# A change to a kernel

A Trainium2 kernel in raw Bass. Each change is traced through the code before it is run; then its result is given, and at the end why.

## The inputs

From the reference program:

~~~python
D_MODEL = 1024
BATCH = 1
SEQ = 256
DEPTH = 1
EPS = 1e-6
CONV_WIDTH = D_MODEL
CONV_K = 3
GDN_HEADS = 8
GDN_DK = 128
GDN_DV = 128
GDN_CONV_K = 4
GDN_CHUNK = 64
GDN_QK = GDN_HEADS * GDN_DK
GDN_VW = GDN_HEADS * GDN_DV
D_FF = 256 * ((8 * D_MODEL // 3 + 255) // 256)
FFN_CONV_K = 3
IN_SPLITS = (CONV_WIDTH, CONV_WIDTH, CONV_WIDTH, GDN_QK, GDN_QK, GDN_VW, GDN_VW, GDN_HEADS, GDN_HEADS, D_MODEL, D_MODEL)
IN_WIDTH = sum(IN_SPLITS)
N_HEADS_A = 8
HEAD_DIM_A = 64
ROPE_DIM_A = HEAD_DIM_A // 4
NOPE_DIM_A = HEAD_DIM_A - ROPE_DIM_A
KV_RANK = 128
IDX_HEADS = 8
IDX_DIM = 32
IDX_ROPE_DIM = IDX_DIM // 4
TOPK_MAX = 256
N_HEADS_B = 8
HEAD_DIM_B = 64
WIDTH_A = N_HEADS_A * HEAD_DIM_A
WIDTH_B = N_HEADS_B * HEAD_DIM_B
MIX_WIDTH = WIDTH_A + WIDTH_B
Q_BLOCK = 128
ROPE_THETA = 500000.0
PEER_HEADS = 8
N_KEYS = 128
N_EXPERTS = N_KEYS * N_KEYS
PEER_KEY_DIM = 128
PEER_TOPK = 16
PEER_CHUNK = 128
IN_COLS = sum(IN_SIZES)
_drawn_inputs = setup_inputs
def setup_inputs(seed=0):
    out = dict(first_inputs(seed))
    for name, value in second_inputs(seed + 1).items():
        if name != "x":
            out[name + "_2"] = value
    return out
def setup_inputs(seed=0):
    import zlib
    import numpy as np
    out = dict(_drawn_inputs(seed))
    spreads = {}
    factors = {'gdn_norm_g': 5.913,
     'norm_ffn_g': 3.335,
     'g_mix_2': 2.732,
     'g_kv_2': 7.882,
     'g_out_a_2': 8.0,
     'g_out_b_2': 8.0,
     'g_ffn_2': 5.813}
    for name, (base, spread) in spreads.items():
        noise = np.random.default_rng([zlib.crc32(name.encode()), seed]).standard_normal(out[name].shape)
        drawn = base * np.exp(spread * noise) if base else spread * noise
        out[name] = jnp.asarray(drawn.astype(out[name].dtype))
    for name, factor in factors.items():
        out[name] = (out[name] * factor).astype(out[name].dtype)
    return out
~~~

## The kernel

This version passes the check below. Parts that the changes do not touch are left out, as marked.

~~~python
from contextlib import ExitStack
import numpy as np
import concourse.bass as bass
from concourse import mybir
F32 = mybir.dt.float32
U32 = mybir.dt.uint32
I32 = mybir.dt.int32
ALU = mybir.AluOpType
ACT = mybir.ActivationFunctionType
AX = mybir.AxisListType
P = 128
S = 256
NT = S // P
D = 1024
KT = D // P
H = 8
# ... lines 17 to 19 left out
TAKE, PK = 64, 16
THETA = 500000.0
TWO_PI = (6.28125, 0.0019350051879882812, 3.019915981956753e-07)
SLOTS, DIAGS, LAG, LEAD = 7, 8, 2, 2
FF = 2816
FT = FF // P
BANK = 512
# ... lines 27 to 31 left out
C_NEG = 2 * P
C_IOTA = C_NEG + NT * S
# ... lines 34 to 36 left out
C_END = C_HALF + 2
# ... lines 38 to 79 left out
SETS = NT * P
NS = 3
# ... lines 82 to 94 left out
class Chain:
    def __init__(self, eng, sem):
        self.eng, self.sem, self.n = eng, sem, 0
    def __call__(self, ins):
        ins.then_inc(self.sem, 1)
        self.n += 1
    def wait(self):
        self.eng.wait_ge(self.sem, self.n)
PAIR0 = 79
UNITS = 8
STEPS = 17
# ... lines 106 to 110 left out
def pair_table():
# ... lines 112 to 117 left out
    table, wide, at = {}, 4, PAIR0
    for name in names:
        if name == "|":
            wide = 2
            continue
        b = at % 4 if wide == 4 else len(table) % 2
# ... lines 124 to 134 left out
def slot_table():
    free, table, held, known = list(range(SLOTS)), [], {}, SLOTS
    for g in range(SETS):
# ... lines 138 to 142 left out
        turn, before = held.get(i, (0, None))
# ... lines 144 to 146 left out
GATHER = slot_table()
def weight_blocks(A):
    w_in = A["w_in"][0].rearrange("(k p) n -> p k n", p=P)
    at = {"bg": 0, "cg": 1024, "xv": 2048, "q": 3072, "k": 4096, "v": 5120, "z": 6144, "ga": 7184, "gb": 8208}
    out = []
    count = {}
    def add(name, src, k, n, signal, by):
        count[signal] = count.get(signal, 0) + by
        out.append((name, src, k, n, signal, count[signal]))
    def inp(name, half):
        c = at[name] + half * BANK
        add(name, w_in[:, :, c:c + BANK], KT, BANK, "pair_ready", 2)
    for name in ("q", "k", "v"):
        inp(name, 0), inp(name, 1)
    add("ab", w_in[:, :, 7168:7184], KT, 16, "ab_ready", 1)
    inp("z", 0), inp("z", 1)
    for half in range(2):
# ... lines 164 to 167 left out
    for name, w in (("wa", "w_a_out"), ("wb", "w_b_out"), ("wo", "w_o")):
        for half in range(2):
            src = A[w][0].rearrange("(k p) n -> p k n", p=P)[:, :, half * BANK:(half + 1) * BANK]
            add(name, src, KT, BANK, *(("wo_ready", 3 if half == 0 else 1) if name == "wo" else ("pair_ready", 2)))
    up = A["w_up"][0].rearrange("(k p) (g n) -> p k g n", p=P, g=2)
    down = A["w_down"][0].rearrange("(k p) n -> p k n", p=P)
    for m in range(UPS):
        if m in (0, UPS - 1):
            count["pair_ready"] += 9 if m else 4
        add("up", up[:, :, :, 2 * P * m:2 * P * (m + 1)], KT, 4 * P, "pair_ready", 2)
        if m % 2 == 0 and m >= 2:
            add("down", down[:, 2 * m - 4:2 * m, :], 4, D, "down_ready", 2)
    add("down", down[:, FT - 2:FT, :], 2, D, "down_ready", 0)
    w2 = A["w_in_2"][0].rearrange("(k p) n -> p k n", p=P)
# ... lines 182 to 188 left out
    for name, w in (("wout", "w_out_2"), ("wpq", "w_peer_q_2")):
        for half in range(2):
            src = A[w][0].rearrange("(k p) n -> p k n", p=P)[:, :, half * BANK:(half + 1) * BANK]
# ... lines 192 to 195 left out
PIECE_FROM += [(w, c, 256) for w in ("w_out_2", "w_peer_q_2") for c in range(0, D, 256)]
# ... lines 197 to 207 left out
def program(nc, A, out):
    ctx = ExitStack()
    with ctx:
        def sb(name, shape, dt=F32):
            return ctx.enter_context(nc.sbuf_tensor(name, shape, dt))
        def sem(name):
            return ctx.enter_context(nc.semaphore(name))
        cst = sb("cst", [P, C_END])
        vec = sb("vec", [P, VT * P])
        x = sb("x", [P, NT, D])
        xc = sb("xc", [P, D + NT * D])
        hT = sb("hT", [P, KT, S])
        wr = [sb(f"wr{i}", [P, KT * BANK]) for i in range(NS)]
        small = sb("small", [H, 6, S])
        gate_par = sb("gate_par", [H, 4])
        stat = sb("stat", [P, 48])
        ssum = sb("ssum", [P, 64])
        Gtok = sb("Gtok", [P, NT, 2 * H])
        kbs = sb("kbs", [P, H])
# ... lines 227 to 232 stand in the diff
        h2 = [psum[:, 4 * BANK:6 * BANK], psum[:, 2 * BANK:4 * BANK]]
        early = xc[:, 0:E_END]
        xn = xc[:, D:].rearrange("p (t d) -> p t d", t=NT)
        ident = cst[:, C_ID:C_ID + P]
        ones = cst[:, C_ONE:C_ONE + P]
        def region(kb, n):
# ... lines 239 to 252 left out
        DT, LT, X, XT, Vb = (heads16(62 + 8 * i) for i in range(5))
# ... lines 254 to 265 left out
        nfg = region(90, D)
        ada = [region(34 + 16 * i, 4096).rearrange("p (k n) -> p k n", k=KT) for i in range(2)]
        acc = region(66, 6 * D)
        csil = sb("csil", [P, KT])
        modc = sb("modc", [P, 2, KT])
        modb = region(34, 4 * D).rearrange("p (m n) -> p m n", m=4)
# ... lines 272 to 292 left out
        fbw = sb("fbw", [P, KT, H])
        posi = sb("posi", [P, NT], I32)
        trig = sb("trig", [P, 4, NT * 24])
        amax = sb("amax", [P, 32])
        iws = sb("iws", [P, NT, H])
        top8 = sb("top8", [P, 8])
# ... lines 299 to 301 left out
        gffn, gfin, keys = region(82, D), region(82, D), region(86, P)
        keysT = sb("keysT", [P, P])
        diag = region(90, DIAGS * P).rearrange("p (r c) -> p r c", r=DIAGS)
        cand = region(94, 2 * S).rearrange("p (h c) -> p h c", h=2)
        hot = region(96, 4 * S)
        top = region(100, 64).rearrange("p (g c) -> p g c", g=4)
        topf = region(100, 128)[:, 64:128].rearrange("p (g c) -> p g c", g=4)
        topi = arena[:, 100 * 256 + 128:100 * 256 + 192].bitcast(U32).rearrange("p (g c) -> p g c", g=4)
        best = region(100, 224)[:, 192:224]
        bpos = arena[:, 100 * 256 + 224:101 * 256].bitcast(U32)
        babu = arena[:, 101 * 256:101 * 256 + 64].bitcast(U32).rearrange("p (m c) -> p m c", m=2)
# ... lines 313 to 318 stand in the diff
        gated = region(66, 2 * BANK).rearrange("p (r n) -> p r n", r=2)
        spare = region(28, D)
        s = {n: sem(n) for n in SEMAPHORES}
        ada_in = [sem(f"ada_in{i}") for i in range(2)]
# ... lines 323 to 328 stand in the diff
        landed = [16 * sum(2 if b[0] in ("up", "ab") else 1 for b in blocks[i % NS:i + 1:NS]) for i in range(len(blocks))]
        def slot(i):
            k, n = blocks[i][2:4]
            return wr[i % NS][:, 0:k * n].rearrange("p (k n) -> p k n", k=k)
        ab = wr[6 % NS][:, 0:KT * (32 + H)].rearrange("p (k n) -> p k n", k=KT)
        pieces = [A[f"piece{j}"] for j in range(len(PIECE_FROM))]
        wpq0 = next(i for i, b in enumerate(blocks) if b[0] == "wpq")
        gring = [wr[(wpq0 + i // 2 - 1) % NS][:, (i % 2) * 2 * D:(i % 2 + 1) * 2 * D] for i in range(SLOTS - 1)]
        gring = [first_slot[:, :]] + gring
        gring += [xc[:, 0:2 * D]] + [region(kb0, 2 * D) for kb0 in (8, 19, 70, 50, 58)]
# ... lines 339 to 357 left out
        def _(sp):
            for t in range(NT):
                sp.dma_start(x[:, t, :], A["x"][0, t * P:(t + 1) * P, :]).then_inc(x0_in[t], 16)
            sp.dma_start(cst[:, 0:C_NEG], A["consts"][:, 0:C_NEG]).then_inc(s["const_in"], 16)
            def vector_rows(pieces, signal):
                for name, row, m, r0 in pieces:
                    flat = A[name]
                    while len(flat.shape) > 2:
                        flat = flat.rearrange("a b c -> (a b) c")
                    if len(flat.shape) == 1:
                        flat = flat.unsqueeze(0)
                    src = flat.rearrange("a (r c) -> (a r) c", c=P)
# ... lines 370 to 373 left out
            w_ada = A["w_ada_2"][0].rearrange("(k p) n -> p k n", p=P)
            for i, (name, src, k, cols, _, _) in enumerate(blocks):
# ... lines 376 to 385 left out
                elif name == "up":
# ... lines 387 to 391 left out
                if i == 1:
                    vector_rows(VEC_PIECES[VEC_FIRST:], "vec_in")
                    for j, par in enumerate(("gdn_A_log", "gdn_dt_bias")):
                        sp.dma_start(gate_par[:, j:j + 1], A[par].rearrange("a h -> h a")).then_inc(s["vec_in"], 16)
                    sp.dma_start(gate_par[:, 3:4], A["b_forget_2"].rearrange("a h -> h a")).then_inc(s["vec_in"], 16)
                    sp.dma_start(posi[:, :], A["positions_2"][0].rearrange("(t p) -> p t", p=P),
                                 allow_slow_non_contiguous=True).then_inc(s["vec_in"], 16)
                if i == 2:
                    sp.dma_start(cst[:, C_NEG:], A["consts"][:, C_NEG:C_END]).then_inc(s["const_rest"], 16)
                    sp.dma_start(early, A["consts"][:, C_END:]).then_inc(s["const_rest"], 16)
# ... lines 402 to 407 left out
                if name == "tok":
                    sp.wait_ge(s["wuk_zero"], 1)
                    sp.dma_start(wuk[:, :, ROPE:], A["w_uk_2"][0]).then_inc(s["small_in"], 16)
                    sp.dma_start(wuv, A["w_uv_2"][0].rearrange("r h n -> r (h n)")).then_inc(s["small_in"], 16)
                    sp.dma_start(fbw[:, :, :], A["w_in_2"][0].rearrange("(k p) n -> p k n", p=P)[:, :, 2488:2496]).then_inc(s["small_in"], 16)
                    sp.wait_ge(s["pair_ready"], MOD0 + 9)
                    sp.dma_start(gffn, A["g_ffn_2"][0].partition_broadcast(P)).then_inc(s["ffg_in"], 16)
                    for n, key in enumerate(("peer_keys1_2", "peer_keys2_2")):
                        sp.dma_start(keys[:, n * 64:(n + 1) * 64], A[key][0]).then_inc(s["ffg_in"], 16)
# ... lines 417 to 419 left out
                if name == "wo" and blocks[i - 1][0] == "wo":
                    sp.wait_ge(s["mix_done"], 4)
                    sp.dma_start(nfg, A["norm_final_g"].partition_broadcast(P)).then_inc(s["row_in"], 16)
# ... lines 423 to 426 left out
            sp.wait_ge(s["eid_done"], H)
            sp.dma_start(gfin, A["g_final_2"].partition_broadcast(P)).then_inc(s["fin_row_in"], 16)
            sp.wait_ge(s["final_done"], 1)
            sp.dma_start(out[0, 0:P, :], x[:, 0, :]).then_inc(s["out_done"], 16)
            for half in range(2):
                sp.wait_ge(s["final_done"], 2 + half)
                c = slice(half * BANK, (half + 1) * BANK)
# ... lines 434 to 436 left out
        def _(pe):
# ... lines 438 to 440 left out
            def wide(i, act):
# ... lines 442 to 709 left out
            def by_token(t, name, cols, ticks=()):
# ... lines 711 to 716 left out
                else:
                    for half in range(2):
                        for k in range(KT):
# ... lines 720 to 723 left out
                            mm = nc.tensor.matmul(o[:, half * cols:(half + 1) * cols], hT[:, k, tiles_of[t]], w[:, k, :],
# ... lines 725 to 754 left out
            def index_scores(t, j):
# ... lines 756 to 758 left out
                r = slice(IDX * j, IDX * (j + 1))
# ... lines 760 to 768 left out
            def keys_a(t):
                emptied(pe, f"idx{t}")
                o = claim_bank(f"kn{t}")
                for f in range(4):
                    c = slice(f * P, (f + 1) * P)
# ... lines 774 to 779 left out
            def logits(t, unit):
# ... lines 781 to 790 left out
                for f, h in enumerate(att_heads(pr)):
                    r = 64 * (h % 2)
                    c = slice(f * n, (f + 1) * n)
                    mm = nc.tensor.matmul(o[:, c], q[r:r + 64, h // 2, :], k[r:r + 64, h // 2, 0:n], start=True, stop=not br,
                                          skip_group_check=True)
                    if br:
                        mm = nc.tensor.matmul(o[:, c], cst[0:H, C_ID + h:C_ID + h + 1].to_broadcast([H, P]), small[:, 4, 0:n],
# ... lines 798 to 841 left out
            def key_scores(t, j):
                emptied(pe, f"pq{t}{j}")
                for half in range(2):
                    o = claim_bank(f"ks{t}{j}{'ab'[half]}")
                    r = slice(64 * half, 64 * half + 64)
# ... lines 847 to 850 left out
            def until(tick):
                while summed[0] < min(tick - LAG, SETS):
                    n = summed[0]
                    summed[0] += 1
                    t, c = divmod(n, P)
                    slot_of, filling, _ = GATHER[n]
# ... lines 857 to 863 stand in the diff
                                              gring[slot_of][:, D + half * BANK:D + (half + 1) * BANK], start=c == 0, stop=c == P - 1)
                        if n == SETS - 1 and half == 0:
                            mm.then_inc(s["half_done"], 1)
                    mm.then_inc(s["pe_used"], 1)
            for t in range(NT):
                for step in range(UPS - 3, UPS):
# ... lines 870 to 947 left out
            for h, (query, name) in enumerate((("pqz", "ksz"), ("pq00", "ks00"))):
# ... lines 949 to 956 left out
                for half in range(2):
                    o = claim_bank(name + "ab"[half])
                    r = slice(64 * half, 64 * half + 64)
# ... lines 960 to 1027 left out
        def _(act):
            chain = Chain(act, s["act_chain"])
            A_ = nc.scalar.activation
            def first_stats():
                A_(stat[:, 4:5], eps[:, 0:1], ACT.Sqrt)
                for t in range(NT):
# ... lines 1034 to 1036 left out
                    A_(stat[:, 4 + t:5 + t], stat[:, t:t + 1], ACT.Sqrt, scale=1.0 / D, bias=eps[:, 0:1]).then_inc(s["rt_done" if t else "rt0_done"], 1)
            def tile_stats(t, ready, each=2):
# ... lines 1039 to 1041 left out
                A_(stat[:, 4 + t:5 + t], stat[:, t:t + 1], ACT.Sqrt, scale=1.0 / D, bias=eps[:, 0:1]).then_inc(s["rt_done"], 1)
# ... lines 1043 to 1092 left out
            for b in range(4):
                act.wait_ge(s["row_done"], b + 1)
                part = DT.rearrange("p (t h) c -> p t h c", t=NT)[:, :, 2 * b:2 * b + 2, :]
                A_(part, part, ACT.Exp).then_inc(s["dexp_done"], 1)
            for p in range(22, 24):
                evac(p, ya, 4 + 2 * (p - 22), ACT.Copy)
            for p in range(28, 36):
                evac(p, sga if p < 32 else sgb, 2 * ((p - 28) % 4), ACT.Sigmoid)
                if p == 29:
                    for g in range(4):
                        act.wait_ge(s["xx_ready"], g + 1)
                        A_(X[:, 4 * g:4 * g + 4, :], bank[4 + g][:, :], ACT.Copy).then_inc(s["x_done"], 1)
# ... lines 1105 to 1189 left out
            def exps(t, unit):
                br, pr = int(unit < 4), unit % 4
                emptied(act, f"lg{t}{unit}")
                for f, h in enumerate(att_heads(pr)):
                    part = lgs[t][:, unit % (4, 2)[t], f, :]
                    c = (2 * br + t) * H + h
                    m = 2 * (UNITS * t + unit) + f
                    A_(part, part, ACT.Exp, scale=-1.0, bias=amax[:, m:m + 1], accum_out=ssum[:, c:c + 1]).then_inc(s["exp_done"], 1)
# ... lines 1198 to 1218 left out
            def soften(head):
                t, h = divmod(head, H)
                mine = gsoft[:, t, h * PK:(h + 1) * PK]
                act.wait_ge(s["best_done"], head + 1)
# ... lines 1223 to 1354 left out
            A_(stat[:, 5:6], amax[:, 2:3], ACT.Sqrt, scale=1.0 / D, bias=amax[:, 3:4]).then_inc(s["rt_done"], 1)
        @block.vector
        def _(dve):
# ... lines 1358 to 1365 left out
            def norm_evac(n, scale, bias=None):
                for b in range(2, 4):
                    dve.wait_ge(s["tr_done"], 4 * n + b + 1)
                    for f in range(2):
                        k = 2 * b + f
                        V.tensor_scalar(hT[:, k, :], bank[4 + b][:, f * S:(f + 1) * S], scale(k),
                                        bias(k) if bias else None, ALU.mult,
                                        ALU.add if bias else ALU.bypass).then_inc(s["hTd"], 1)
# ... lines 1374 to 1458 left out
            for n, buf in ((0, qT), (1, kT)):
                flat = buf.rearrange("p f s -> p (f s)")
                for b in range(4):
# ... lines 1462 to 1465 left out
                    V.tensor_tensor(flat[:, c], flat[:, c], rn[:, c], ALU.mult).then_inc(s["qk_done"], 1)
            def convolved(p, half):
                for i in range(2):
                    src = pair(p + i)
                    part = ya[:, 4 * half + 2 * i:4 * half + 2 * i + 2, :]
                    dve.wait_ge(bank_free[(p + i - 2) % 4], (p + i - 2) // 4 + 1)
                    chain.wait()
                    V.tensor_tensor(t1, src, part, ALU.mult).then_inc(bank_free[(p + i) % 4], 1)
# ... lines 1474 to 1476 left out
            def gated_by(p, half):
                chain.wait()
                for i in range(2):
                    src = pair(p + 2 + i)
                    part = ya[:, 4 * half + 2 * i:4 * half + 2 * i + 2, :]
                    V.tensor_tensor(part, src, part, ALU.mult).then_inc(bank_free[(p + 2 + i) % 4], 1)
# ... lines 1483 to 1542 left out
            for a in range(4):
                own = slice(32 * a, 32 * a + 32)
                V.scalar_tensor_tensor(out=Lblk[own], in0=LT[own, :, 32 * a + BLK:32 * a + 2 * BLK], scalar=cst[own, C_HALF + 1:C_HALF + 2],
                                       in1=Lblk[own], op0=ALU.mult, op1=ALU.add).then_inc(s["blk_done"], 1)
# ... lines 1547 to 1554 left out
            for n in range(8):
# ... lines 1556 to 1565 left out
                V.tensor_tensor(dst, src, scale.unsqueeze(2).to_broadcast([P, 4, P]), ALU.mult).then_inc(s["tok_done"], 1)
# ... lines 1567 to 1572 left out
            for lv in range(LEVELS - LEVEL0):
                for g in range(4):
# ... lines 1575 to 1580 left out
                    V.tensor_tensor(XT[:, c, :], XT[:, c, :], srcT, ALU.subtract).then_inc(s["x_done"], 1)
            for g in range(2):
# ... lines 1583 to 1585 left out
                V.tensor_tensor(u[:, c, :], u[:, c, :], bank[g][:, :].rearrange("p (h c) -> p h c", h=4),
                                ALU.subtract).then_inc(s["vn_done"], 1)
            flat, zflat = oT.rearrange("p f s -> p (f s)"), zT.rearrange("p f s -> p (f s)")
            dve.wait_ge(s["o_done"], 4)
            for b in range(4):
# ... lines 1591 to 1597 left out
                V.tensor_tensor(flat[:, c], flat[:, c], rn[:, c], ALU.mult).then_inc(s["y_done"], 1)
            for p in range(36, 40):
                part = sga[:, 2 * (p - 36):2 * (p - 36) + 2, :]
                V.tensor_tensor(part, pair(p), part, ALU.mult).then_inc(bank_free[p % 4], 1)
            for p in range(40, 44):
# ... lines 1603 to 1605 left out
                V.tensor_tensor(sgb[:, c, :], sgb[:, c, :], sga[:, c, :], ALU.add).then_inc(s["mix_done"], 1)
# ... lines 1607 to 1610 left out
            def add_to_x(t, ready, count, done):
                for n in range(2):
                    dve.wait_ge(s[ready], count(n))
                    c = slice(n * BANK, (n + 1) * BANK)
                    V.tensor_tensor(x[:, t, c], x[:, t, c], bank[4 + 2 * n + t][:, :], ALU.add).then_inc(s[done], 1)
# ... lines 1616 to 1625 left out
            for m in range(UPS):
# ... lines 1627 to 1633 left out
                for j in ADA_AT.get(m, ()):
# ... lines 1635 to 1637 left out
                    part = acc[:, j * BANK:(j + 1) * BANK]
# ... lines 1639 to 1646 left out
                if m == UPS - 2:
# ... lines 1648 to 1651 left out
                    V.scalar_tensor_tensor(out=modc[:, 1, :], in0=src[:, KT:2 * KT], scalar=1.0, in1=vec[:, c:c + KT],
                                           op0=ALU.add, op1=ALU.mult).then_inc(bank_free[(MOD0 + 8) % 4], 1)
# ... lines 1654 to 1672 left out
            def rotate(t, buf, heads, half, at):
                x1, x2 = buf[:, :, 0:half], buf[:, :, half:2 * half]
                shape = [P, heads, half]
                sin = tri[:, t, at:at + half].unsqueeze(1).to_broadcast(shape)
                cos = tri[:, t, 12 + at:12 + at + half].unsqueeze(1).to_broadcast(shape)
# ... lines 1678 to 1682 left out
                chain(V.tensor_tensor(x1, tmp[0], tmp[1], ALU.subtract))
                V.tensor_tensor(x2, tmp[2], tmp[3], ALU.add).then_inc(s["rope_done"], 1)
            def rotate_tok(t):
# ... lines 1686 to 1688 left out
                rotate(t, tokp[:, P:P + ROPE].unsqueeze(1), 1, ROPE // 2, 0)
                dve.wait_ge(s["rope_done"], 3 * t + 2)
                chain(V.tensor_copy(krp[:, :, 0:ROPE], tokp[:, P:P + ROPE].unsqueeze(1).to_broadcast([P, 2, ROPE])))
                chain(V.tensor_copy(ikrep.rearrange("p (r n) -> p r n", r=4), tokp[:, 400:432].unsqueeze(1).to_broadcast([P, 4, IDX])))
# ... lines 1693 to 1700 left out
            def forget_logits(t):
                c = slice(t * P, (t + 1) * P)
                dve.wait_ge(s["pair_ready"], filled(f"fb{t}"))
                V.tensor_scalar(small[:, 0, c], bank_of(f"fb{t}")[0:H, 0:P], gate_par[:, 3:4], -1.0, ALU.add,
# ... lines 1705 to 1709 left out
            def forget_sums(t):
                c = slice(t * P, (t + 1) * P)
                dve.wait_ge(s["fb_act"], t + 1)
                chain(V.scalar_tensor_tensor(out=small[:, 3, c], in0=small[:, 0, c], scalar=0.0, in1=small[:, 1, c],
                                             op0=ALU.max, op1=ALU.add))
                chain.wait()
                V.tensor_tensor_scan(small[:, 4, c], ones[0:H, :], small[:, 3, c], 0.0 if t == 0 else small[:, 4, P - 1:P],
                                     ALU.mult, ALU.add).then_inc(s["cum_done"], 1)
            def index_sum(t, j):
                n = (t + 1) * P
                emptied(dve, f"sc{t}{'abcd'[j]}")
                part = score[:, 0:n]
                for b in range(2):
                    src = rls[t][:, j % (4, 2)[t], b, :]
                    w = iws[:, t, 4 * b + j:4 * b + j + 1]
                    if j == 0 and b == 0:
                        ins = V.tensor_scalar(part, src, w, None, ALU.mult)
                    else:
                        ins = V.scalar_tensor_tensor(out=part, in0=src, scalar=w, in1=part, op0=ALU.mult, op1=ALU.add)
# ... lines 1729 to 1734 left out
            neg = [cst[:, C_NEG + t * S:C_NEG + t * S + (t + 1) * P] for t in range(NT)]
            def mask_scores(t):
                n = (t + 1) * P
                chain(V.tensor_tensor(work[:, 0:n], score[:, 0:n], neg[t], ALU.add))
                chain.wait()
            def take_round(t):
                part = work[:, 0:(t + 1) * P]
                chain(V.max(top8[:, :], part))
                chain.wait()
                chain(V.match_replace(part, top8[:, :], part, FAR))
                chain.wait()
            def mask_taken(t):
# ... lines 1747 to 1749 left out
                chain(V.scalar_tensor_tensor(out=negA[:, 0:n], in0=negA[:, 0:n], scalar=-BIG, in1=neg[t], op0=ALU.add, op1=ALU.add))
                chain.wait()
            def mask_logits(t, unit):
# ... lines 1753 to 1756 left out
                for f in range(2):
                    m = 2 * (UNITS * t + unit) + f
                    ins = V.tensor_tensor_reduce(lgs[t][:, unit % ring, f, :], bank_of(name)[:, f * n:(f + 1) * n],
                                                 neg[t] if unit < 4 else negA[:, 0:n], -1.0, -FAR, ALU.add, ALU.min, amax[:, m:m + 1])
                    if f:
                        ins.then_inc(empties(name), 1)
            def branch_rows(t, br):
# ... lines 1764 to 1769 left out
                V.tensor_tensor(xn[:, t, br * BANK:(br + 1) * BANK].rearrange("p (h n) -> p h n", h=H),
                                bank[(4, 2)[t] + br][:, :].rearrange("p (h n) -> p h n", h=H),
                                ssum[:, 32 + b * H:32 + (b + 1) * H].unsqueeze(2).to_broadcast([P, H, 64]),
                                ALU.mult).then_inc(s["orow_done"], 1)
            def branch_norm(t, br):
# ... lines 1775 to 1779 left out
                part = xn[:, t, br * BANK:(br + 1) * BANK]
                V.tensor_scalar(part, part, stat[:, 24 + c:25 + c], None, ALU.mult).then_inc(s["xn_done"], 1)
            def gain_evac(t):
                name, c = f"ma{t}", VEC["g_out_a_2"][0]
                dve.wait_ge(s["pair_ready"], filled(name))
                V.tensor_tensor(hT[:, 0:4, t * P:(t + 1) * P], bank_of(name)[:, :].rearrange("p (k c) -> p k c", k=4),
                                vec[:, c:c + 4].unsqueeze(2).to_broadcast([P, 4, P]), ALU.mult).then_inc(empties(name), 1)
            def gated_add(t, ready, counts, gate, done, banks):
                for n in range(2):
                    c = slice(n * BANK, (n + 1) * BANK)
# ... lines 1790 to 1792 left out
                    V.tensor_tensor(x[:, t, c], x[:, t, c], gated[:, n, :], ALU.add).then_inc(s[done], 1)
            def peer_rows(t):
                dve.wait_ge(s["x3_done"], 2 * t + 2)
                inverse_root(t, 8 + t)
                for n in range(2):
                    c = slice(n * BANK, (n + 1) * BANK)
                    chain(V.scalar_tensor_tensor(out=xn[:, t, c], in0=x[:, t, c], scalar=stat[:, 6 + t:7 + t],
                                                 in1=modb[:, 2, c], op0=ALU.mult, op1=ALU.mult))
                    chain.wait()
                    V.tensor_tensor(xn[:, t, c], xn[:, t, c], modb[:, 1, c], ALU.add).then_inc(s["xn_done"], 1)
            def peer_evac(t):
                name = f"g{t}b"
# ... lines 1805 to 1813 stand in the diff
                flat = [hot[:, half * S:(half + 1) * S].rearrange("p (j a) -> p j a", a=PK) for half in halves]
                def scores(half):
                    return scr[t][:, half, h, :]
                if step == 0:
                    for half in "ab":
                        emptied(dve, f"ksz{half}" if head == 0 else f"ks{t}{h // 2}{half}")
                    chain.wait()
# ... lines 1821 to 1834 left out
                if step == 4:
# ... lines 1836 to 1838 left out
                    chain(V.tensor_tensor(sums.rearrange("p (a b) -> p a b", a=PK), top[:, 0, :].unsqueeze(2).to_broadcast([P, PK, PK]),
                                          top[:, 1, :].unsqueeze(1).to_broadcast([P, PK, PK]), ALU.add))
                if step == 5:
                    chain.wait()
                    chain(V.tensor_copy(topf[:, 0:2, :], topi[:, 0:2, :]))
                    chain(V.max(best[:, first], sums))
                if step == 6:
                    chain.wait()
                    chain(V.max_index(bpos[:, first], best[:, first], sums))
                if step == 7:
                    chain.wait()
                    chain(V.match_replace(sums, best[:, first], sums, FAR))
                if step == 8:
                    chain.wait()
                    chain(V.max(best[:, second], sums))
# ... lines 1854 to 1887 stand in the diff
                if step == 0:
                    dve.wait_ge(s["soft_done"], head + 1)
                    chain(V.tensor_reduce(stat[:, 32 + h:33 + h], mine, AX.X, ALU.add))
                if step == 1:
                    chain.wait()
                    chain(V.reciprocal(stat[:, 40 + h:41 + h], stat[:, 32 + h:33 + h]))
# ... lines 1894 to 1903 left out
            def until(tick):
                while dotted[0] < min(tick, SETS):
# ... lines 1906 to 1908 left out
                    if n < 5:
                        for step in (range(9), (9, 10), (11, 12), (13, 14), (15, 16))[n]:
                            route(1, step)
# ... lines 1912 to 1914 left out
                    if n >= PK + 4 and (n - 4) % PK == 0 and (n - 4) // PK + 1 < 2 * H:
                        route((n - 4) // PK + 1, STEPS - 1)
                    if n >= 4 and 2 <= (n - 4) // PK + 2 < 2 * H:
                        route((n - 4) // PK + 2, (n - 4) % PK)
                    if n % PK in (8, 9, 10) and n // PK + 1 < 2 * H:
                        softmax_sum(n // PK + 1, n % PK - 8)
                    if n == P + 36:
                        gated_add(0, "pe_used", (P, P), 3, "x_final", (6, 7))
                    if n == P + 52:
                        finish(0)
# ... lines 1925 to 1931 stand in the diff
            turn_evac("h0b", 0)
            finish_block(1)
            dve.wait_ge(s["act_done"], UPS)
            chain(V.memset(krp[:, :, :], 0.0))
            dve.wait_ge(s["sin_done"], 1)
            rotate_tok(0)
            forget_logits(0)
            dve.wait_ge(s["ffg_in"], 48)
            chain(V.scalar_tensor_tensor(out=modb[:, 2, :], in0=modb[:, 2, :], scalar=1.0, in1=gffn, op0=ALU.add, op1=ALU.mult))
# ... lines 1941 to 1963 left out
            branch_norm(0, 1)
            branch_rows(0, 0)
            turn_evac("h1b", 1)
            branch_norm(0, 0)
            gain_evac(0)
            gated_add(0, "wout_ready", (1, 2), 0, "x3_done", (6, 7))
# ... lines 1970 to 1977 stand in the diff
            until(14)
            index_sum(1, 0)
            until(15)
            index_sum(1, 1)
            until(21)
            index_sum(1, 2)
# ... lines 1984 to 2018 left out
            until(SETS)
            dve.wait_ge(s["half_done"], 1)
            for n in range(2):
                c = slice(n * BANK, (n + 1) * BANK)
                if n:
                    dve.wait_ge(s["pe_used"], SETS)
                chain(V.tensor_tensor(gated[:, n, :], bank[n][:, :], modb[:, 3, c], ALU.mult))
                chain.wait()
                V.tensor_tensor(x[:, 1, c], x[:, 1, c], gated[:, n, :], ALU.add).then_inc(s["x_final"], 1)
# ... lines 2028 to 2030 left out
            for n in range(2):
                c = slice(n * BANK, (n + 1) * BANK)
# ... lines 2033 to 2035 left out
        def _(pool):
            G = nc.gpsimd
            pool.wait_ge(s["const_in"], 16)
            for n, buf in ((0, qT), (1, kT)):
# ... lines 2040 to 2042 left out
                G.tensor_tensor(sq, buf.rearrange("p f s -> p (f s)"), buf.rearrange("p f s -> p (f s)"),
                                ALU.mult).then_inc(s["sq_done"], 1)
            rows_of = ident.rearrange("p (b r) -> p r b", r=BLK).unsqueeze(3).to_broadcast([P, BLK, P // BLK, BLK])
            G.tensor_tensor(same_row.rearrange("p r (b i) -> p r b i", i=BLK), rows_of, rows_of, ALU.mult).then_inc(s["pick_done"], 1)
            for lv in range(LEVELS - LEVEL0):
                off = early[:, E_OFF + lv * P:E_OFF + (lv + 1) * P].unsqueeze(1).to_broadcast([P, 4, P])
                for g in range(4):
# ... lines 2050 to 2054 left out
                    G.tensor_tensor(Loff[:, 4 * g:4 * g + 4, :], LT[:, 4 * g:4 * g + 4, :], off,
                                    ALU.mult).then_inc(s["loff_done"], 1)
            pool.wait_ge(s["mix_done"], 4)
            G.memset(region(106, H * 64), 0.0).then_inc(s["wuk_zero"], 1)
            G.memset(acc, 0.0).then_inc(s["acc_zero"], 1)
            pool.wait_ge(s["acc_zero"], 1)
            pool.dma_start(acc[0:1, :], A["b_ada_2"]).then_inc(s["acc_in"], 16)
            for m in range(UPS):
# ... lines 2063 to 2065 left out
                G.tensor_tensor(act_ffn[:, 2 * m:2 * m + 2, :], sg[:, m % 2, :, :], raw2[:, (2 * m + 1) % 4, :, :],
                                ALU.mult).then_inc(s["act_done"], 1)
            def expert_diagonal(n):
# ... lines 2069 to 2071 left out
                if c % PK == 0:
                    pool.wait_ge(s["norm_done"], n // PK + 1)
                pool.wait_ge(s["gelu_done"], n + 1)
                G.tensor_scalar(diag[:, n % DIAGS, :], ident, wgt[:, t, c:c + 1], gsoft[:, t, c:c + 1], ALU.mult,
                                ALU.mult).then_inc(s["diag_done"], 1)
            laid = 0
            for n in range(SETS):
                t, c = divmod(n, P)
                slot_of, _, before = GATHER[n]
# ... lines 2081 to 2085 left out
                elif n == 3:
                    pool.wait_ge(s["pair_ready"], filled("pq01"))
                elif n == 5:
                    pool.wait_ge(s["pair_ready"], filled("pq03"))
                elif n == SLOTS:
                    pool.wait_ge(s["h2_done"], 1)
                elif n in JOIN:
                    if JOIN[n] == 3:
                        pool.wait_ge(s["pv_ready"], 2 * UNITS)
# ... lines 2095 to 2106 stand in the diff
    import concourse.bacc as bacc
    from concourse.bass_utils import run_bass_kernel_spmd as run
    nc = bacc.Bacc("TRN2", target_bir_lowering=False, num_devices=1)
    arrays, args = {}, {}
    for name in INPUTS:
        a = np.ascontiguousarray(inputs[name])
        arrays[f"in_{name}"] = a
        args[name] = nc.dram_tensor(f"in_{name}", a.shape, mybir.dt.from_np(a.dtype), kind="ExternalInput").ap()
    both = np.concatenate([inputs["peer_u_2"][0], inputs["peer_v_2"][0]], axis=1)
    arrays["peer_uv"] = both
    args["peer_uv"] = nc.dram_tensor("peer_uv", both.shape, mybir.dt.from_np(both.dtype), kind="ExternalInput").ap()
    for j, rows in enumerate(piece_rows(inputs)):
        arrays[f"piece{j}"] = rows
        args[f"piece{j}"] = nc.dram_tensor(f"piece{j}", rows.shape, mybir.dt.from_np(rows.dtype), kind="ExternalInput").ap()
    arrays["consts"] = constant_table()
    args["consts"] = nc.dram_tensor("consts", (P, C_END + E_END), F32, kind="ExternalInput").ap()
    out = nc.dram_tensor("out", (1, S, D), F32, kind="ExternalOutput").ap()
    program(nc, args, out)
    return run(nc, [arrays], core_ids=[0]).results[0]["out"]
~~~

## The check

Each version is built for the chip and then run in the instruction-level simulator with its race detector on. The run must end, and the outputs must be finite and agree with the reference within bounds. A version can fail by a data race, a semaphore race, a deadlock, NaN or inf, wrong values, a read of memory that it has not written, or a refusal by the build. The simulator fills memory that was never written with NaN and refuses most reads of bytes that still belong to an earlier tile.

## Change 1, to the kernel above

~~~diff
--- before.py
+++ after.py
@@ -227,6 +227,7 @@
         egt = sb("egt", [P, H])
         eps = sb("eps", [P, 2])
         arena = sb("arena", [P, 110 * 256])
+        xu = sb("last_ids", [P, 2], U32)
         first_slot = sb("first_slot", [P, 2 * D])
         psum = ctx.enter_context(nc.psum_tensor("psum", [P, 8 * BANK], F32))
         bank = [psum[:, i * BANK:(i + 1) * BANK] for i in range(8)]
@@ -313,6 +314,7 @@
         babf = region(101, 128)[:, 64:128].rearrange("p (m c) -> p m c", m=2)
         pick = region(101, 192)[:, 128:192].rearrange("p (m c) -> p m c", m=2)
         eid = arena[:, 102 * 256:103 * 256].bitcast(U32).rearrange("p (t c) -> p t c", t=NT)
+        last_eid = xu[:, 0:2]
         gsoft = region(103, NT * P).rearrange("p (t c) -> p t c", t=NT)
         dots = region(104, NT * P).rearrange("p (t c) -> p t c", t=NT)
         wgt = region(105, NT * P).rearrange("p (t c) -> p t c", t=NT)
@@ -323,6 +325,7 @@
         x0_in = [sem(f"x0_in{t}") for t in range(NT)]
         w_in = [sem(f"w_in{i}") for i in range(NS)]
         g_in = [sem(f"g_in{i}") for i in range(SLOTS + sum(JOIN.values()))]
+        last_in = [sem(f"last_in{i}") for i in range(2)]
         p_in = [sem(f"p_in{i}") for i in range(2)]
         bank_free = [sem(f"bank_free{i}") for i in range(4)]
         blocks = weight_blocks(A)
@@ -857,7 +860,10 @@
                     if n == P:
                         emptied(pe, "ks13a")
                         emptied(pe, "ks13b")
-                    pe.wait_ge(g_in[slot_of], 16 * (filling + 1))
+                    if n < SETS - 1:
+                        pe.wait_ge(g_in[slot_of], 16 * (filling + 1))
+                    else:
+                        pe.wait_ge(last_in[1], 16)
                     pe.wait_ge(s["diag_done"], n + 1)
                     for half in range(2):
                         mm = nc.tensor.matmul(bank[(6, 0)[t] + half][:, :], diag[:, n % DIAGS, :],
@@ -1805,9 +1811,10 @@
                 dve.wait_ge(s["pair_ready"], filled(name))
                 V.tensor_copy(hT[:, 4:8, t * P:(t + 1) * P],
                               bank_of(name)[:, :].rearrange("p (k c) -> p k c", k=4)).then_inc(empties(name), 1)
-            def route(head, step):
+            def route(head, step, part=slice(0, PK)):
                 t, h = divmod(head, H)
-                cols = slice(h * PK, (h + 1) * PK)
+                cols = slice(h * PK + part.start, h * PK + part.stop)
+                wide = part.stop - part.start
                 halves = range(2)
                 first, second = slice(0, 8), slice(8, PK)
                 sums = cand[:, 0, :]
@@ -1854,34 +1861,38 @@
                 if step == 9:
                     chain.wait()
                     chain(V.max_index(bpos[:, second], best[:, second], sums))
-                    V.tensor_scalar(gsoft[:, t, cols], best[:, 0:PK], best[:, 0:1], None, ALU.subtract).then_inc(s["best_done"], 1)
+                    V.tensor_scalar(gsoft[:, t, h * PK:(h + 1) * PK], best[:, 0:PK], best[:, 0:1], None, ALU.subtract).then_inc(s["best_done"], 1)
                 if step == 10:
                     chain.wait()
-                    chain(V.tensor_scalar(babu[:, 0, 0:PK], bpos[:, 0:PK], 4, None, ALU.logical_shift_right))
-                    chain(V.tensor_scalar(babu[:, 1, 0:PK], bpos[:, 0:PK], 15, None, ALU.bitwise_and))
+                    chain(V.tensor_scalar(babu[:, 0, part], bpos[:, part], 4, None, ALU.logical_shift_right))
+                    chain(V.tensor_scalar(babu[:, 1, part], bpos[:, part], 15, None, ALU.bitwise_and))
                 if step == 11:
                     chain.wait()
-                    chain(V.tensor_copy(babf[:, :, 0:PK], babu[:, :, 0:PK]))
+                    chain(V.tensor_copy(babf[:, :, part], babu[:, :, part]))
                 if step == 12:
                     chain.wait()
-                    iota = cst[:, C_IOTA:C_IOTA + PK].unsqueeze(1).to_broadcast([P, PK, PK])
+                    iota = cst[:, C_IOTA:C_IOTA + PK].unsqueeze(1).to_broadcast([P, wide, PK])
                     for half in halves:
-                        chain(V.tensor_tensor(flat[half], babf[:, half, 0:PK].unsqueeze(2).to_broadcast([P, PK, PK]), iota, ALU.is_equal))
+                        chain(V.tensor_tensor(flat[half][:, part, :], babf[:, half, part].unsqueeze(2).to_broadcast([P, wide, PK]), iota, ALU.is_equal))
                 if step == 13:
                     chain.wait()
                     for half in halves:
-                        chain(V.tensor_tensor(flat[half], flat[half], topf[:, half, :].unsqueeze(1).to_broadcast([P, PK, PK]), ALU.mult))
+                        chain(V.tensor_tensor(flat[half][:, part, :], flat[half][:, part, :], topf[:, half, :].unsqueeze(1).to_broadcast([P, wide, PK]), ALU.mult))
                 if step == 14:
                     chain.wait()
                     for half in halves:
-                        chain(V.tensor_reduce(pick[:, half, 0:PK], flat[half], AX.X, ALU.add))
+                        chain(V.tensor_reduce(pick[:, half, part], flat[half][:, part, :], AX.X, ALU.add))
                 if step == 15:
                     chain.wait()
-                    chain(V.scalar_tensor_tensor(out=pick[:, 0, 0:PK], in0=pick[:, 0, 0:PK], scalar=float(P), in1=pick[:, 1, 0:PK],
+                    chain(V.scalar_tensor_tensor(out=pick[:, 0, part], in0=pick[:, 0, part], scalar=float(P), in1=pick[:, 1, part],
                                                  op0=ALU.mult, op1=ALU.add))
                 if step == 16:
                     chain.wait()
-                    V.tensor_copy(eid[:, t, cols], pick[:, 0, 0:PK]).then_inc(s["eid_done"], 1)
+                    if head == NT * H - 1:
+                        chain(V.tensor_scalar(last_eid[:, 0:1], pick[:, 0, PK - 1:PK], 2.0, None, ALU.mult))
+                        chain(V.tensor_scalar(last_eid[:, 1:2], pick[:, 0, PK - 1:PK], 2.0, 1.0, ALU.mult, ALU.add))
+                        chain.wait()
+                    V.tensor_copy(eid[:, t, cols], pick[:, 0, part]).then_inc(s["eid_done"], 1)
             def softmax_sum(head, step):
                 t, h = divmod(head, H)
                 mine = gsoft[:, t, h * PK:(h + 1) * PK]
@@ -1925,7 +1936,10 @@
                     if c == 0:
                         dve.wait_ge(s["h2_done"], t + 1)
                     slot_of, filling, _ = GATHER[n]
-                    dve.wait_ge(g_in[slot_of], 16 * (filling + 1))
+                    if n < SETS - 1:
+                        dve.wait_ge(g_in[slot_of], 16 * (filling + 1))
+                    else:
+                        dve.wait_ge(last_in[0], 16)
                     V.tensor_tensor_reduce(gring[slot_of][:, 0:D], h2[t], gring[slot_of][:, 0:D], 1.0, 0.0, ALU.mult, ALU.add,
                                            dots[:, t, c:c + 1]).then_inc(s["dot_done"], 1)
             finish_block(0)
@@ -1970,8 +1984,14 @@
             peer_rows(0)
             peer_evac(0)
             rotate_tok(1)
-            for step in range(STEPS):
+            for step in range(7):
                 route(0, step)
+            for step in range(10, STEPS):
+                route(0, step, slice(0, PK // 2))
+            for step in range(7, 10):
+                route(0, step)
+            for step in range(10, STEPS):
+                route(0, step, slice(PK // 2, PK))
             forget_logits(1)
             until(10)
             forget_sums(1)
@@ -2095,12 +2115,21 @@
                         pool.wait_ge(s["oss_done"], 4)
                     else:
                         pool.wait_ge(s["pair_ready"], filled("ks13b"))
-                if n % PK == 0:
-                    pool.wait_ge(s["eid_done"], n // PK + 1)
+                if n == 0:
+                    pool.wait_ge(s["eid_done"], 1)
+                elif n == PK // 2:
+                    pool.wait_ge(s["eid_done"], 2)
+                elif n % PK == 0:
+                    pool.wait_ge(s["eid_done"], n // PK + 2)
                 if before is not None:
                     pool.wait_ge(s["pe_used"], before + 1)
-                G.indirect_dma_start(gring[slot_of], None, A["peer_uv"],
-                                     bass.IndirectOffsetOnAxis(ap=eid[:, t, c:c + 1], axis=0)).then_inc(g_in[slot_of], 16)
+                if n < SETS - 1:
+                    G.indirect_dma_start(gring[slot_of], None, A["peer_uv"],
+                                         bass.IndirectOffsetOnAxis(ap=eid[:, t, c:c + 1], axis=0)).then_inc(g_in[slot_of], 16)
+                else:
+                    for half in range(2):
+                        G.indirect_dma_start(gring[slot_of][:, half * D:(half + 1) * D], None, A["peer_uv"].rearrange("e (s n) -> (e s) n", s=2),
+                                             bass.IndirectOffsetOnAxis(ap=last_eid[:, half:half + 1], axis=0)).then_inc(last_in[half], 16)
             for n in range(laid, SETS):
                 expert_diagonal(n)
 def kernel(**inputs):
~~~

### Trace

1. The diff, in order.
- New SBUF tensor `last_ids` [P, 2] U32, viewed as `last_eid`.
- New semaphores `last_in0` and `last_in1`.
- PE `until`: for n = 255 the wait moves from `g_in[slot_of]` to `last_in[1]`.
- `route` gains `part`. Steps 10 to 16 touch only that part of `babu`, `babf`, `flat` (in `hot`), `pick` and `eid`. Head 15 also writes `last_eid`.
- DVE dots: n = 255 waits on `last_in[0]`.
- DVE head 0: steps 0-6, then 10-16 on 0:8, then 7-9, then 10-16 on 8:16.
- Pool: `eid_done` thresholds change, and the last gather becomes two half-row gathers.

2. Does head 0 have its operands in the new order? Step 6 chains `max_index(bpos[:, first], ...)`. Step 10 with part 0:8 starts with `chain.wait()` and reads `bpos[:, 0:8]`, which is exactly that output. `topf` comes from step 5, also chained. Steps 12 and 13 write `flat[half][:, 0:8, :]` in `hot` (96 to 100), while `sums` is `cand[:, 0, :]` (94 to 96). Steps 7 to 9 therefore still find their candidates, and the second pass reads `bpos[:, 8:16]` behind its own wait. Values are right for both halves.

3. Do the shapes agree? For 0:8, `wide` = 8. The left side is [P, 8, 16], `babf` broadcasts to [P, 8, 16], and `iota` and `topf` broadcast to the same. The reduce gives 8 columns of `pick`. In the default call `wide` = 16 and `cols` is the old slice. `gsoft` at step 9 uses the full head slice explicitly. `best_done` still rises once per head, because step 9 runs once for head 0.

4. Are the `eid_done` counts on Pool right? Head 0 now increments twice: 1 after columns 0:8, 2 after columns 8:16. Head 1 gives 3, head h gives h + 2, head 15 gives 17. Pool waits for 1 at n = 0, 2 at n = 8, 3 at n = 16, n // 16 + 2 in general (9 at n = 112), and 17 at n = 240. Each gather reads one column already signalled, and the second half writes other columns. All increments come from DVE. Pool's side closes.

5. Is the last gather sound? Head 15 step 16 writes 2e and 2e + 1 from `pick[:, 0, 15]` through chained instructions and waits for them before the `eid` copy that increments. Pool's wait for 17 thus covers `last_eid`. Values stay below 32768, exact in fp32. The table rearranged to `(e s) n` has rows of 1024, u at 2e and v at 2e + 1, matching `both`. Destinations are the two D-wide halves of the slot. The slot's former user is covered by the `pe_used` wait before both.

6. Could the two gathers mix completions? Each has its own semaphore and full count of 16. The dot reads and writes 0:D after `last_in[0]`; PE reads D:2D after `last_in[1]`. `g_in[slot_of]` loses its last fill, and only n = 255 waited for that fill among the printed lines. The Trainium skill (DMA page) says that only the full 16 means all data landed, and each consumer waits for it.

7. Space: 8 bytes per partition are added. The total depends on `VT` and left-out widths, so it cannot be formed.

8. Who else waits on `eid_done`? SP does, in lines the diff leaves alone:
`sp.wait_ge(s["eid_done"], H)` then `sp.dma_start(gfin, A["g_final_2"].partition_broadcast(P))`.
H is 8. Before the change, count 8 was head 7's step 16, the end of every head of token tile 0. Now count 8 is head 6's step 16, since head h reaches h + 2.

9. What does DVE still do after that count? In `until`, head 6 step 16 is called when (n - 4) // 16 + 1 = 6 with (n - 4) % 16 = 0, that is n = 84. In that same trip, after it, `route((n - 4) // PK + 2, (n - 4) % PK)` is `route(7, 0)`, and head 7's steps run through n = 99. So all of head 7's selection, including its `scores(half)` = `scr[0][:, half, 7, :]` reads, follows the increment that meets SP's wait. Its step 16 is called at n = 100 and makes the count 9, which SP does not ask for.

10. Does `gfin` share bytes with what head 7 reads? `gfin` is `region(82, D)`, units 82 to 86. The line placing `scr` is left out. From the printed layout, each `scr[t]` needs 2 * 8 * 128 floats, 8 units. In the later phase `diag` and the route buffers fill 90 to 106, `gated` 66 to 70, `modb` 34 to 50, and gather slots 8 to 16, 19 to 27, 50 to 66 and 70 to 78. Contiguous room for 8 units in the arena is left at 0 to 8 and 78 to 90. `gffn` and `keys`, in 82 to 87, are early loads, so key scores can take the space afterwards. A wait for exactly all H heads of tile 0 before writing 82 to 86 agrees with `scr[0]` being there. This remains an inference from the layout.

11. If `scr[0]` starts between 78 and 82, does head 7 lie in the overwritten part? With base 82, half 0 of head 7 is at 85.5 to 86, inside. With base 78, half 1 of head 7 is at 85.5 to 86, inside. Any base between also puts a head 7 slice inside. Head 7's first steps read these scores after the increment to 8, and no printed wait orders them against SP's DMA. An early `gfin` write would be a DMA write against DVE reads. `finish(0)` at n = 180 is far later and waits for the row to have arrived; it does not hold the row back.

12. Weighing: the new gather pair, the split arithmetic and Pool's thresholds close. The shared counter has shifted by one for SP, whose threshold stays 8. It no longer provides the order it used to, head 7 before the `gfin` load. The exact placement of `scr` is unprinted, but the layout points to an overlap. The forecast is a data race on arena units 82 to 86 between the `gfin` load and head 7's score reads; wrong values would be the secondary effect.

Verdict before the run: it fails with a data race (chance of passing: 15 in 100).

### Result

The version passed the check. It also gave the right result on a Trainium2 chip.

## Why change 1 passed

A near version was refused by the build:

~~~text
AssertionError: indirect_dma_start: the indexed AP [[2048, 16384], [1, 1024]] (in_ when in_offset is given, out when out_offset is given) must be contiguous. The chip reads each indexed row at base + index * (product of the sizes after the offset axis) and ignores the AP's strides. Index a contiguous view instead, for example flatten the tensor and multiply the indices by the real row stride.
  line 2148, in kernel: program(nc, args, out)
  line 2049, in program: @block.gpsimd
  line 2126, in _: G.indirect_dma_start(gring[slot_of][:, cols], None, A["peer_uv"][:, cols],
~~~

From that version to this one:

~~~diff
--- before.py
+++ after.py
@@ -228,4 +228,5 @@
         eps = sb("eps", [P, 2])
         arena = sb("arena", [P, 110 * 256])
+        xu = sb("last_ids", [P, 2], U32)
         first_slot = sb("first_slot", [P, 2 * D])
         psum = ctx.enter_context(nc.psum_tensor("psum", [P, 8 * BANK], F32))
@@ -314,4 +315,5 @@
         pick = region(101, 192)[:, 128:192].rearrange("p (m c) -> p m c", m=2)
         eid = arena[:, 102 * 256:103 * 256].bitcast(U32).rearrange("p (t c) -> p t c", t=NT)
+        last_eid = xu[:, 0:2]
         gsoft = region(103, NT * P).rearrange("p (t c) -> p t c", t=NT)
         dots = region(104, NT * P).rearrange("p (t c) -> p t c", t=NT)
@@ -1887,4 +1889,8 @@
                 if step == 16:
                     chain.wait()
+                    if head == NT * H - 1:
+                        chain(V.tensor_scalar(last_eid[:, 0:1], pick[:, 0, PK - 1:PK], 2.0, None, ALU.mult))
+                        chain(V.tensor_scalar(last_eid[:, 1:2], pick[:, 0, PK - 1:PK], 2.0, 1.0, ALU.mult, ALU.add))
+                        chain.wait()
                     V.tensor_copy(eid[:, t, cols], pick[:, 0, part]).then_inc(s["eid_done"], 1)
             def softmax_sum(head, step):
@@ -2123,7 +2129,6 @@
                 else:
                     for half in range(2):
-                        cols = slice(half * D, (half + 1) * D)
-                        G.indirect_dma_start(gring[slot_of][:, cols], None, A["peer_uv"][:, cols],
-                                             bass.IndirectOffsetOnAxis(ap=eid[:, t, c:c + 1], axis=0)).then_inc(last_in[half], 16)
+                        G.indirect_dma_start(gring[slot_of][:, half * D:(half + 1) * D], None, A["peer_uv"].rearrange("e (s n) -> (e s) n", s=2),
+                                             bass.IndirectOffsetOnAxis(ap=last_eid[:, half:half + 1], axis=0)).then_inc(last_in[half], 16)
             for n in range(laid, SETS):
                 expert_diagonal(n)
~~~

The easiest place to break was the last fetch, split so that the u half can arrive before the v half. The near version kept the full row id and indexed `A["peer_uv"][:, cols]`, a [16384, 1024] view with row stride 2048. The build refused it. The message gives the deciding rule: the chip reads at base + index * (product of the sizes after the offset axis) and ignores the strides, so index e would have stepped 1024 elements per row instead of 2048.

The passing version indexes a contiguous view, `A["peer_uv"].rearrange("e (s n) -> (e s) n", s=2)`, with 32768 rows of 1024 elements. `last_eid` holds 2e for u and 2e + 1 for v, at most 32767 and exact in fp32. Both writes are chained and followed by `chain.wait()` before the `eid` copy raises `eid_done` to 17, the count Pool awaits at n = 240. So both ids exist before n = 255. Each half has its own `last_in` semaphore, and its reader waits for the full 16; the DMA skill page says only the full count means that all data landed.

The doubled increment of head 0 is matched on Pool by 1, 2, then n // 16 + 2. SP still waits for H, a count now reached one head earlier; the simulator's race detector reported no conflict there.

The trace in hindsight. The forecast of step 12 went wrong. Steps 8 and 9 count correctly: SP's 8 is now met by head 6, before head 7 reads `scr[0]`. Step 10 then says a wait for H heads before writing 82 to 86 "agrees with `scr[0]` being there". No printed line places it; the step's own list also left 0 to 8 free, and `gfin = region(82, D)` shows only the destination. Step 11 tested bases from 78 to 82 and never base 0. A threshold that was once stricter does not prove shared bytes. What the printed code supports is that `eid_done` no longer gives the order, not an overlap and not that no other wait of SP gives it, so it could not carry a forecast of a data race with a chance of passing of only 15 in 100. Step 12 repeated the inference as the finding.

Step 5 reached the right rows and values but did not test whether the indexed view is contiguous, which is the rule the near version broke. Flattening `both` with `s=2` shows that it is: 2 × 1024 fills the 2048-wide row.

To carry over. When an indirect gather is split into part rows, check that the indexed view is contiguous and that the indices are scaled to its row size. When a shared counter gains an increment, recount every waiter, but before calling it a data race check that the freed write and a later access share bytes and that nothing else orders them, the waiter's other waits included.
